# A change to a kernel

A Trainium2 kernel in raw Bass for eight cores. Each change is traced through the code before it is run; then its result is given, and at the end why.

## The inputs

From the reference program:

~~~python
D_MODEL = 1024
BATCH = 4
SEQ = 4096
DEPTH = 1
GRID_W = 64
HEAD_DIM = 64
N_NA_HEADS = D_MODEL // 128
NA_WIDTH = N_NA_HEADS * HEAD_DIM
WIN_H = 8
WIN_W = 16
N_FOURIER_GROUPS = 4
FOURIER_WIDTH = D_MODEL // 2
FOURIER_GROUP_DIM = FOURIER_WIDTH // N_FOURIER_GROUPS
IN_WIDTH = 3 * NA_WIDTH + FOURIER_WIDTH + 2 * D_MODEL
D_FF = 4 * D_MODEL
N_MOD = 6
EPS = 1e-6
def setup_inputs(seed: int = 0) -> dict:
    key = jax.random.key(seed)
    ks = jax.random.split(key, 18)
    f32 = jnp.float32
    def nrm(k, shape, fan_in):
        return jax.random.normal(k, shape, f32) * (fan_in ** -0.5)
    L = DEPTH
    return {
        "x": jax.random.normal(ks[0], (BATCH, SEQ, D_MODEL), f32),
        "c": jax.random.normal(ks[1], (BATCH, D_MODEL), f32),
        "norm1_w": 1.0 + 0.05 * jax.random.normal(ks[2], (L, D_MODEL), f32),
        "norm2_w": 1.0 + 0.05 * jax.random.normal(ks[3], (L, D_MODEL), f32),
        "w_ada": nrm(ks[4], (L, D_MODEL, N_MOD * D_MODEL), D_MODEL) * 0.5,
        "b_ada": 0.02 * jax.random.normal(ks[5], (L, N_MOD * D_MODEL), f32),
        "w_in": nrm(ks[6], (L, D_MODEL, IN_WIDTH), D_MODEL),
        "b_in": 0.02 * jax.random.normal(ks[7], (L, IN_WIDTH), f32),
        "q_norm_w": 1.0 + 0.05 * jax.random.normal(ks[8], (L, HEAD_DIM), f32),
        "k_norm_w": 1.0 + 0.05 * jax.random.normal(ks[9], (L, HEAD_DIM), f32),
        "rpb": 0.1 * jax.random.normal(ks[10], (L, N_NA_HEADS, 2 * WIN_H - 1, 2 * WIN_W - 1), f32),
        "w_na_out": nrm(ks[11], (L, NA_WIDTH, D_MODEL), NA_WIDTH),
        "w_fn_out": nrm(ks[12], (L, FOURIER_WIDTH, D_MODEL), FOURIER_WIDTH),
        "b_fn_out": 0.02 * jax.random.normal(ks[13], (L, D_MODEL), f32),
        "w_o": nrm(ks[14], (L, D_MODEL, D_MODEL), D_MODEL),
        "w_mlp_in": nrm(ks[15], (L, D_MODEL, D_FF), D_MODEL),
        "w_mlp_out": nrm(ks[16], (L, D_FF, D_MODEL), D_FF),
    }
~~~

## The kernel

This version passes the check below. Parts that the changes do not touch are left out, as marked.

~~~python
import contextlib
import numpy as np
import ml_dtypes
import concourse.bass as bass
import concourse.mybir as mybir
from concourse.bass_utils import run_bass_kernel_spmd
F32 = mybir.dt.float32
BF16 = mybir.dt.bfloat16
AF = mybir.ActivationFunctionType
ALU = mybir.AluOpType
AX = mybir.AxisListType
EPS = 1e-6
KB = 1024
ARENA_BYTES = 206 * KB
NEG = -30000.0
LAG = 2
BT_PARTS = (((0, 0, 256), (256, 384, 256)), ((0, 128, 128), (128, 384, 384)), ((0, 256, 640),))
BT_HEAD = 896
ZORD = [0, 32] + list(range(1, 32))
def phase_a_steps():
    qkv = [(kind, idx) for idx in range(4) for kind in "qkv"]
    fold = [x for i in range(8) for x in (qkv[i], ("w", i))] + [("b", 0)] + qkv[8:]
    last = ["q0", "k0", "v0", "q1", "k1", "v1", "q2", "k2", "m0", "q3", "k3", "v2", "K0", "K1", "V0", "K2", "K3", "m1",
            "V1", "v3"]
    groups = [["q0", "q1", "q2", "k0", "q3", "k1", "v0", "k2", "v1", "k3", "v2", "v3"],
              [kind + str(idx) for kind, idx in fold], [kind + str(idx) for kind, idx in qkv], last]
    order = [(g, name) for g, names in enumerate(groups) for name in names]
    base = [[g for g, _ in order].index(i) for i in range(4)]
    inject = {}
    def put(i, *what):
        inject.setdefault(i, []).append(what)
    for g, pairs in enumerate([((0, 2), (4, 3)), ((0, 4), (9, 5)), ((0, 6), (4, 7)), ((0, 8), (7, 9), (13, 10))]):
        for at, q in pairs:
            i = base[g] + at
            put(i, "S", 2 * q)
            put(i + 1, "S", 2 * q + 1)
            put(i + 2, "L", q)
            put(i + 3, "D", q)
            if q <= 8:
                put(i + 5, "B", q, 0)
                put(i + 7, "B", q, 1)
    for h in range(8):
        put(base[2] + 3 + 2 * h, "E", h)
    steps = [("B", 0, 0), ("B", 0, 1), ("B", 1, 0), ("B", 1, 1)]
    pend, seen, j = {}, set(), 0
    for p in range(len(order) + LAG):
        steps += inject.get(p, [])
        if p < len(order):
            g, name = order[p]
            o = 4 if name[0] in "KV" else g
            kind, idx = name[0].lower(), int(name[1])
            steps.append(("P", p, kind, idx, o, j if kind in "qk" else -1, o not in seen))
            seen.add(o)
            if kind in "qk":
                pend[p] = j
                j += 1
        if p - LAG in pend:
            steps.append(("Q", pend.pop(p - LAG)))
    return steps
def filler():
    fill = [[] for _ in range(129)]
    fill[0].append(("T", 0, 0))
    fill[1].append(("T", 0, 1))
    for M in range(8):
        b = 2 + 11 * M
        if M < 6:
            fill[b + 1].append(("S", 22 + 2 * M))
            fill[b + 4].append(("S", 23 + 2 * M))
            fill[b + 6].append(("L", 11 + M))
            fill[b + 7].append(("D", 11 + M))
        for t, h, at in ((0, 0, 1), (0, 1, 3), (1, 0, 7), (1, 1, 9)):
            fill[b + at].append(("V", M, t, h, 0))
            fill[b + at + 1].append(("V", M, t, h, 1))
        for t, e, at in ((0, 0, 6), (0, 1, 7), (1, 0, 11), (1, 1, 12)):
            fill[b + at].insert(0, ("X", M, t, e))
        if M < 7:
            fill[b + 5].append(("T", M + 1, 0))
            fill[b + 10].append(("T", M + 1, 1))
    for i in range(6):
        fill[8 + 10 * i].append(("m", 2 + i))
# ... lines 81 to 85 left out
def build_program():
    nc = bass.Bass("TRN2", target_bir_lowering=False)
    def din(name, shape, dt=F32):
        return nc.dram_tensor(name, list(shape), dt, kind="ExternalInput").ap()
# ... lines 90 to 105 left out
    out_d = nc.dram_tensor("out", [2048, 1024], F32, kind="ExternalOutput").ap()
    S_d = nc.dram_tensor("scr_rows", [64, 64, 512], BF16, kind="Internal").ap()
# ... lines 108 to 118 left out
    STEPS = phase_a_steps()
    PROJ = [s for s in STEPS if s[0] == "P"]
    NP = len(PROJ)
    QK = [s for s in PROJ if s[5] >= 0]
    NQ = len(QK)
    KJ = [s[5] for s in QK if s[2] == "k"]
    NK = len(KJ)
    EVP = {s[1]: n + 1 for n, s in enumerate(s for s in PROJ if s[5] < 0)}
    FIRST = {kind: min(s[1] for s in PROJ if s[2] == kind) for kind in "qkvwbm"}
    PM = [s[1] for s in PROJ if s[2] == "m"]
    PWB = max(s[1] for s in PROJ if s[2] in "wb")
    ITEMS = [(lp, h) for lp in range(16) for h in range(8)]
    FILL = filler()
    STEPS16 = [(qt, tb) for qt in range(4) for tb in range(4)]
    BEG, END, EVA, EVD = {}, {}, {}, {}
    def use_ends(key, by_act):
        END[key] = len(END) + 1
        if by_act:
            EVA[key] = len(EVA) + 1
        else:
            EVD[key] = len(EVD) + 1
# ... lines 140 to 152 left out
    AT = {n: key for key, n in BEG.items()}
    es = contextlib.ExitStack()
    with es:
        arena = es.enter_context(nc.sbuf_tensor("arena", [128, ARENA_BYTES // 2], BF16))
        PS_all = es.enter_context(nc.psum_tensor("ps_all", [128, 4096], F32))
        def sem(name):
            return es.enter_context(nc.semaphore(name))
        def V(off, shape, dt):
            n = int(np.prod(shape[1:]))
            esz = 2 if dt == BF16 else 4
            off = int(off)
            assert off % 4 == 0 and off + n * esz <= ARENA_BYTES, (off, shape)
            v = arena[0:shape[0], off // 2:(off + n * esz) // 2]
            if dt == F32:
                v = v.bitcast(F32)
            if len(shape) == 3:
                v = v.rearrange("p (a b) -> p a b", a=shape[1])
            elif len(shape) == 4:
                v = v.rearrange("p (a b c) -> p a b c", a=shape[1], b=shape[2])
            return v
        def bank(k):
            return PS_all[:, k * 512:(k + 1) * 512]
        def pair(k):
            return PS_all[:, k * 1024:(k + 1) * 1024]
        def bank_bf(k):
            return bank(k).bitcast(BF16)
        def bc(ap, shape):
            return ap.to_broadcast(list(shape))
# ... lines 181 to 188 left out
        gs1 = V(2368, [128, 8], F32)
        gs2 = V(2400, [128, 8], F32)
        ppx = V(2432, [128, 32], F32)
        sh1, sh2 = ppx[:, 0:8], ppx[:, 16:24]
# ... lines 193 to 203 left out
        hT_own = V(14 * KB, [128, 8, 2048], BF16)
# ... lines 205 to 229 left out
        XC_OFF = [155 * KB, 155 * KB + 2560, 155 * KB + 5120, 187 * KB, 187 * KB + 2560]
# ... lines 231 to 233 left out
        YT = V(80 * KB, [128, 4, 2048], BF16)
# ... lines 235 to 239 left out
        stga = [V(o * KB, [128, 512], F32) for o in (187, 191)]
        stgb = [V(o * KB, [128, 512], F32) for o in (189, 84)]
        mT = V(96 * KB, [128, 8, 2048], BF16)
        sa = [V((62 + i * 2) * KB, [128, 512], F32) for i in range(2)]
        sbg = [V((66 + i * 2) * KB, [128, 512], F32) for i in range(2)]
        t1 = [V((70 + i * 2) * KB, [128, 512], F32) for i in range(2)]
        t2 = [V((74 + i * 2) * KB, [128, 512], F32) for i in range(2)]
        stgo = [V((155 + i * 4) * KB, [128, 1024], F32) for i in range(2)]
        Wo = V(187 * KB, [128, 8, 1024], BF16)
        acc = [V((131 + 4 * g if g < 8 else 62 + 4 * (g - 8) if g < 12 else 80 + 4 * (g - 12)) * KB, [128, 1024], F32)
               for g in range(16)]
        W1q = [V(46 * KB, [128, 8, 1024], BF16), V(96 * KB, [128, 8, 1024], BF16)]
        W2q = [V(163 * KB, [128, 8, 1024], BF16), V(112 * KB, [128, 8, 1024], BF16)]
        stg2 = [V((179 + i * 4) * KB, [128, 1024], F32) for i in range(2)]
        h2T = V(14 * KB, [128, 8, 2048], BF16)
        xs2 = [V(o * KB, [128, 1024], BF16) for o in (128, 78, 203, 6)]
        junk2 = V(4 * KB, [128, 1024], BF16)
        aTq = [V((187 + i * 8) * KB, [128, 8, 512], BF16) for i in range(2)]
        sqf = [V(o * KB, [128, 512], F32) for o in (128, 203)]
        s_cst, s_sm, s_gbc = sem("cst_in"), sem("smalls_in"), sem("gbc_in")
        s_wa, s_sc, s_rep = [sem(f"wada_in{i}") for i in range(4)], sem("silu"), sem("silu_rep")
        s_mod, s_m1, s_vk, s_ak = sem("mod1_mm"), sem("mod1_ready"), sem("dve_own"), sem("act_own")
        s_win = {k: sem(f"w{k}_in") for k in "qrkvw"}
        s_ss, s_lnx = sem("x_ss"), sem("x_ln")
        s_x, s_rst, s_xs = [sem(f"x_in{i}") for i in range(3)], sem("x_rstd"), sem("xs_ready")
        s_tp, s_tpe = sem("tp_done"), sem("hT_ready")
        s_pj, s_pe_ev = sem("proj_done"), sem("proj_out")
        s_sq, s_bn, s_ln, s_rs, s_qk, s_kw = sem("qk_sq"), sem("qk_sum"), sem("qk_ln"), sem("qk_rstd"), sem("qk_normed"), sem("k_weighted")
        s_twb, s_bt, s_bte, s_wa2, s_m2 = sem("twb_in"), [sem(f"btab_in{i}") for i in range(8)], sem("btab_exp"), sem("wada2_in"), sem("mod2_ready")
        s_S, s_ex, s_P, s_PV = sem("scores"), sem("exp"), sem("probs"), sem("pv")
        s_rec, s_fin = sem("att_rec"), sem("att_norm")
        s_mu, s_mA, s_mD = sem("spare_mm"), sem("spare_act"), sem("spare_dve")
        s_x1w, s_xc, s_zB = [sem("x1_out0"), sem("x1_out1")], [sem(f"xc_in{i}") for i in range(5)], sem("z_lower")
        s_wna, s_wg, s_wf, s_wfn = sem("wna_in"), [sem(f"wg_in{i}") for i in range(4)], [sem("wf_in0"), sem("wf_in1")], sem("wfn_ready")
        s_mg, s_sa, s_sb, s_t1, s_t2, s_m = sem("mg_mm"), sem("sig_a"), sem("sig_b"), sem("mg_t1"), sem("mg_t2"), sem("mT_ready")
        s_so, s_wo = [sem("wo_in0"), sem("wo_in1")], sem("wo_ready")
        s_xr, s_C, s_acc = [sem(f"xr_in{i}") for i in range(4)], sem("wo_mm"), sem("acc_x1")
        s_xs2, s_tp2, s_h2 = sem("xs2_ready"), sem("tp2_done"), sem("h2T_ready")
        s_w1 = [sem("w1_in0"), sem("w1_in1")]
        s_st2, s_w2 = [sem("w2_in0"), sem("w2_in1")], sem("w2_ready")
        s_u, s_sqf, s_a, s_d, s_ac2, s_out = sem("up_mm"), sem("up_sq"), sem("up_act"), sem("down_mm"), sem("acc_add"), sem("out_done")
        def spare_free(e, key):
            n = BEG[key]
            if n >= 2:
                old = AT[n - 2]
                if old in EVA:
                    e.wait_ge(s_mA, EVA[old])
                else:
                    e.wait_ge(s_mD, EVD[old])
        def spare(key):
            return bank(6 + BEG[key] % 2)
        def zcols(k1):
            return Zv[:, k1:k1 + 1] if k1 in (0, 32) else Zv[:, k1:65 - k1:64 - 2 * k1]
        def pe_program(e):
            def mod2(out, i):
                if i in (0, 1, 6, 7):
                    for kc in range(8):
                        ins = e.matmul(out, lhsT=screp[:, kc, :], rhs=wada2[:, kc, :], start=(kc == 0), stop=(kc == 7))
                else:
                    for cb in range(4):
                        for kc in range(8):
                            ins = e.matmul(out[:, cb:cb + 1], lhsT=wada2[:, kc, cb * 128:(cb + 1) * 128],
                                           rhs=scb[:, kc:kc + 1], start=(kc == 0), stop=(kc == 7))
                return ins
            def transposes(q, half):
                b = 2 * q + half
                tp = bank_bf(b if b < 4 else 0)
                e.wait_ge(s_xs, 2 * q + 2)
                if b >= 4:
                    e.wait_ge(s_tpe, b)
                for k in range(4):
                    for t in range(2):
                        kc = 4 * half + k
                        ins = e.transpose(out=tp[:, k * 256 + t * 128:k * 256 + (t + 1) * 128],
                                          in_=xs[(2 * q + t) % 4][:, kc * 128:(kc + 1) * 128], identity=ident)
                ins.then_inc(s_tp)
            e.wait_ge(s_cst, 16)
            for q in range(2):
                for half in range(2):
                    transposes(q, half)
            e.wait_ge(s_rep, 1)
            for nb in range(4):
                e.wait_ge(s_wa[nb], 16)
                for cb in range(4):
                    for kc in range(8):
                        ins = e.matmul(bank(7)[:, nb * 4 + cb:nb * 4 + cb + 1],
                                       lhsT=wada_buf[nb][:, kc, cb * 128:(cb + 1) * 128], rhs=scb[:, kc:kc + 1],
                                       start=(kc == 0), stop=(kc == 7))
            ins.then_inc(s_mod)
            for s in STEPS:
                if s[0] == "B":
                    if s[1] >= 2:
                        transposes(s[1], s[2])
                elif s[0] == "P":
                    _, p, kind, idx, o, j, first = s
                    if first:
                        e.wait_ge(s_tpe, 4 * o + 4 if o < 4 else 18)
                    if p >= 6:
                        old = PROJ[p - 6]
                        if old[5] >= 0:
                            e.wait_ge(s_qk, old[5] + 1)
                        else:
                            e.wait_ge(s_pe_ev, EVP[p - 6])
                    if kind in "qkvw" and p == FIRST[kind]:
                        e.wait_ge(s_win[kind], 16 if kind == "q" else 32)
                    if (kind, idx, o) == ("q", 2, 0):
                        e.wait_ge(s_win["r"], 16)
                    out = bank(1 + p % 6)
                    hts = hT_own[:, :, o * 512:(o + 1) * 512] if o < 4 else hTh
                    n = 512 if o < 4 else 256
                    if kind in "qk":
# ... lines 351 to 377 left out
            def scores(it):
                lp, h = ITEMS[it]
                c1, hp = max(lp + 2, 3), h // 2
                if it >= 2:
                    e.wait_ge(s_ex, it)
                for jj in range(4 if lp < 2 else 5):
                    for t in range(2):
                        pr = slice(64 * t, 64 * t + 64)
                        ins = e.matmul(pair(t)[:, jj * 128:(jj + 1) * 128],
                                       lhsT=kT[pr, hp, (c1 - jj) * 128:(c1 - jj + 1) * 128],
                                       rhs=qT[pr, hp, lp * 128:(lp + 1) * 128], start=True, stop=True)
                ins.then_inc(s_S)
            def att_tp(lp):
                key = ("att", lp)
                e.wait_ge(s_fin, 2 * lp + 2)
                spare_free(e, key)
                tpa = spare(key).bitcast(BF16)
                attf = att[lp % 2].rearrange("p a b -> p (a b)")
                for hp in range(4):
                    ins = e.transpose(out=tpa[:, hp * 128:(hp + 1) * 128], in_=attf[:, hp * 128:(hp + 1) * 128],
                                      identity=ident)
                ins.then_inc(s_mu)
# ... lines 400 to 476 left out
            for it in range(32):
                oc, tb = it // 4, it % 4
                kb = 4 * (it % 2)
                cols = slice(tb * 512, (tb + 1) * 512)
                oA = slice(oc * 128, (oc + 1) * 128)
                oG = slice((oc % 2) * 128, (oc % 2 + 1) * 128)
                if it % 8 == 0:
                    e.wait_ge(s_wg[it // 8], 32)
                if it >= 2:
                    e.wait_ge(s_t2, it - 1)
                for kc in range(8):
                    e.matmul(bank(kb), lhsT=WgA[oc // 2][:, kc, oG], rhs=hT_own[:, kc, cols], start=(kc == 0), stop=(kc == 7))
                for kc in range(8):
                    e.matmul(bank(kb + 1), lhsT=WgB[oc // 2][:, kc, oG], rhs=hT_own[:, kc, cols], start=(kc == 0),
                             stop=(kc == 7))
                for hp in range(4):
                    e.matmul(bank(kb + 2), lhsT=Wna[:, hp, oA], rhs=attT[:, hp, cols], start=(hp == 0),
                             stop=(hp == 3))
                for gq in range(4):
                    ins = e.matmul(bank(kb + 3), lhsT=Wfn[:, gq, oA], rhs=YT[:, gq, cols], start=(gq == 0),
                                   stop=(gq == 3))
                ins.then_inc(s_mg)
            def tp2(q):
                e.wait_ge(s_xs2, 2 * q + 2)
                for half in range(2):
                    b = 2 * q + half
                    if b >= 2:
                        e.wait_ge(s_h2, b - 1)
                    for k in range(4):
                        for t in range(2):
                            kc = 4 * half + k
                            ins = e.transpose(out=bank_bf(4 + half)[:, k * 256 + t * 128:k * 256 + (t + 1) * 128],
                                              in_=xs2[(2 * q + t) % 4][:, kc * 128:(kc + 1) * 128], identity=ident)
                    ins.then_inc(s_tp2)
            e.wait_ge(s_t2, 32)
            e.wait_ge(s_m, 32)
            e.wait_ge(s_wo, 8)
            for g in range(16):
                if g >= 2:
                    e.wait_ge(s_acc, g - 1)
                for half in range(2):
                    hc = slice(half * 512, (half + 1) * 512)
                    for oc in range(8):
                        ins = e.matmul(pair(g % 2)[:, hc], lhsT=mT[:, oc, g * 128:(g + 1) * 128], rhs=Wo[:, oc, hc],
                                       start=(oc == 0), stop=(oc == 7))
                ins.then_inc(s_C)
                if g >= 3 and g % 2 == 1:
                    tp2((g - 3) // 2)
            tp2(7)
            def up(i):
                qt, tb = STEPS16[i]
                if tb == 0:
                    e.wait_ge(s_w1[qt % 2], 128 * (qt // 2 + 1))
                for fc in range(8):
                    n = 8 * i + fc
                    if n >= 4:
                        e.wait_ge(s_a, n - 3)
                    for kc in range(8):
                        ins = e.matmul(bank(n % 4), lhsT=W1q[qt % 2][:, kc, fc * 128:(fc + 1) * 128],
                                       rhs=h2T[:, kc, tb * 512:(tb + 1) * 512], start=(kc == 0), stop=(kc == 7))
                    ins.then_inc(s_u)
            def down(i):
                qt, tb = STEPS16[i]
                if tb == 0:
                    e.wait_ge(s_w2, 8 * (qt + 1))
                e.wait_ge(s_a, 8 * (i + 1))
                for tl in range(4):
                    for half in range(2):
                        n = 8 * i + 2 * tl + half
                        if n >= 4:
                            e.wait_ge(s_ac2, n - 3)
                        hc = slice(half * 512, (half + 1) * 512)
                        for fc in range(8):
                            ins = e.matmul(bank(4 + n % 4), lhsT=aTq[i % 2][:, fc, tl * 128:(tl + 1) * 128],
                                           rhs=W2q[qt % 2][:, fc, hc], start=(fc == 0), stop=(fc == 7))
                        ins.then_inc(s_d)
            e.wait_ge(s_acc, 16)
            e.wait_ge(s_h2, 16)
            up(0)
            for i in range(16):
                if i + 1 < 16:
                    up(i + 1)
                down(i)
        def act_program(e):
            own = 0
            def square(n):
                e.wait_ge(s_x[n % 3], 16 * (n // 3 + 1))
                e.activation(out=junk, in_=xin[n % 3], func=AF.Square, accum_out=stat[:, n:n + 1]).then_inc(s_ss)
            def rnorm(q):
                st = stat[:, 2 * q:2 * q + 2]
                e.wait_ge(s_ss, 2 * q + 2)
                e.activation(out=st, in_=st, func=AF.Ln, scale=1.0, bias=eps1k).then_inc(s_lnx)
                e.wait_ge(s_lnx, q + 1)
                e.activation(out=st, in_=st, func=AF.Exp, scale=-0.5).then_inc(s_rst)
            e.wait_ge(s_sm, 16)
            e.activation(out=sc_sb, in_=c_sb, func=AF.Silu).then_inc(s_sc)
            e.wait_ge(s_vk, 1)
            for q in range(2):
                for n in (2 * q, 2 * q + 1):
                    if n >= 1:
                        e.wait_ge(s_ss, n)
                    square(n)
                rnorm(q)
            for s in STEPS:
                if s[0] == "S":
                    e.wait_ge(s_ss, s[1])
                    square(s[1])
                elif s[0] == "L":
                    rnorm(s[1])
                elif s[0] == "P" and s[5] >= 0:
                    p, j = s[1], s[5]
                    n = 512 if s[4] < 4 else 256
                    bcol = s[3] + (4 if s[2] == "k" else 0)
                    e.wait_ge(s_pj, p + 1)
                    if j >= 3:
                        e.wait_ge(s_bn, j - 2)
                    e.activation(out=sq[j % 3][:, 0:n], in_=bank(1 + p % 6)[:, 0:n], func=AF.Square,
                                 bias=bin_pp[:, bcol:bcol + 1], scale=1.0).then_inc(s_sq)
                elif s[0] == "Q":
                    j = s[1]
# ... lines 597 to 599 left out
                    if j >= 2:
                        e.wait_ge(s_qk, j - 1)
                    e.activation(out=rs, in_=bank(7)[:, 0:n], func=AF.Ln, scale=1.0, bias=eps64).then_inc(s_ln)
                    e.wait_ge(s_ln, j + 1)
                    e.activation(out=rs, in_=rs, func=AF.Exp, scale=-0.5).then_inc(s_rs)
                elif s[0] == "E":
                    h = s[1]
                    e.wait_ge(s_bt[h], 16)
                    e.activation(out=btab[:, h, :], in_=btab[:, h, :], func=AF.Exp).then_inc(s_bte)
            def exp(it):
                nk = 512 if it < 16 else 640
                e.wait_ge(s_S, it // 2 + 1)
                if it >= 3:
                    e.wait_ge(s_P, it - 2)
                e.activation(out=tmpS[it % 3][:, 0:nk], in_=pair(it % 2)[:, 0:nk], func=AF.Exp).then_inc(s_ex)
            def fill(f):
                if f[0] == "S":
# ... lines 617 to 620 left out
                elif f[0] == "V" and f[4] == 1:
                    _, M, t, h, _ = f
                    e.wait_ge(s_mu, END[f[:4]])
                    if M >= 1:
                        e.wait_ge(s_mu, END[("X", M - 1, t, 1)])
                    e.activation(out=Vb[2 * t + h], in_=spare(f[:4]), func=AF.Copy).then_inc(s_mA)
                elif f[0] == "X" and f[3] == 1:
                    _, M, t, _ = f
                    e.wait_ge(s_mu, END[f])
                    if M >= 1:
                        e.wait_ge(s_x1w[t], 32 * M)
                    e.activation(out=X1b[t][:, 1, :], in_=spare(f), func=AF.Copy).then_inc(s_mA)
                elif f[0] == "Z":
                    k1 = f[1]
# ... lines 635 to 637 left out
                    if k1 == 0:
                        e.wait_ge(s_PV, 96)
                    e.activation(out=zcols(k1)[64:128], in_=zin[64:128, 1, 0:w], func=AF.Copy).then_inc(s_zB)
            e.wait_ge(s_qk, NQ)
            exp(0)
# ... lines 643 to 650 left out
            for it in range(32):
                oc, kb, st = it // 4, 4 * (it % 2), it % 2
                e.wait_ge(s_mg, it + 1)
                if it >= 2:
                    e.wait_ge(s_t2, it - 1)
                e.activation(out=sa[st], in_=bank(kb), func=AF.Sigmoid, bias=bin_pp[:, 16 + oc:17 + oc],
                             scale=1.0).then_inc(s_sa)
                e.activation(out=sbg[st], in_=bank(kb + 1), func=AF.Sigmoid, bias=bin_pp[:, 24 + oc:25 + oc],
                             scale=1.0).then_inc(s_sb)
            e.wait_ge(s_wo, 8)
            for g in range(16):
                st = stat[:, 40 + g:41 + g]
                e.wait_ge(s_acc, g + 1)
                e.activation(out=junk2, in_=acc[g], func=AF.Square, accum_out=st).then_inc(s_ak)
                own += 1
                e.wait_ge(s_ak, own)
                e.activation(out=st, in_=st, func=AF.Ln, scale=1.0, bias=eps1k).then_inc(s_ak)
                own += 1
                e.wait_ge(s_ak, own)
                e.activation(out=st, in_=st, func=AF.Exp, scale=-0.5).then_inc(s_ak)
                own += 1
                e.wait_ge(s_ak, own)
                if g >= 4:
                    e.wait_ge(s_tp2, 2 * ((g - 4) // 2) + 2)
                e.activation(out=xs2[g % 4], in_=acc[g], func=AF.Copy, scale=st).then_inc(s_xs2)
            for n in range(128):
                e.wait_ge(s_u, n + 1)
                if n >= 2:
                    e.wait_ge(s_a, n - 1)
                e.activation(out=sqf[n % 2], in_=bank(n % 4), func=AF.Square).then_inc(s_sqf)
        def dve_program(e):
            own = 0
# ... lines 683 to 694 left out
            def scale_x(q):
                e.wait_ge(s_rst, q + 1)
                if q >= 11:
                    e.wait_ge(s_mu, END[("T", q - 11, 1)])
                elif q >= 2:
                    e.wait_ge(s_tp, 2 * (q - 2) + 2)
                for n in (2 * q, 2 * q + 1):
                    e.tensor_scalar(out=xs[n % 4], in0=xin[n % 3], scalar1=stat[:, n:n + 1], scalar2=None,
                                    op0=ALU.mult).then_inc(s_xs)
# ... lines 704 to 708 left out
            e.wait_ge(s_vk, own)
            e.scalar_tensor_tensor(out=gs1, in0=ppx[:, 8:16], scalar=1.0, in1=n1w32, op0=ALU.add,
                                   op1=ALU.mult).then_inc(s_m1)
            e.wait_ge(s_m1, 1)
            def mod2(out, i, signal):
                sec, half = (4 + i) // 2, (4 + i) % 2
                if sec in (2, 5):
                    dst = (gate1_bc if sec == 2 else gate2_bc)[:, half * 512:(half + 1) * 512]
                    if i == 0:
                        e.wait_ge(s_gbc, 32)
                    e.tensor_tensor(out=dst, in0=out, in1=dst, op=ALU.add).then_inc(signal)
                else:
                    c0 = (sec - 1) * 8 + half * 4
                    e.tensor_tensor(out=ppx[:, c0:c0 + 4], in0=out[:, 0:4],
                                    in1=bada_pp[:, sec * 8 + half * 4:sec * 8 + half * 4 + 4], op=ALU.add).then_inc(signal)
            for s in STEPS:
                if s[0] == "D":
                    scale_x(s[1])
                elif s[0] == "B":
                    _, q, half = s
                    b = 2 * q + half
                    dst = hT_own[:, :, q * 256:(q + 1) * 256] if q < 8 else hTh
                    e.wait_ge(s_tp, b + 1)
                    for k in range(4):
                        kc = 4 * half + k
                        tp = bank_bf(b if b < 4 else 0)
                        ins = e.tensor_scalar(out=dst[:, kc, :], in0=tp[:, k * 256:(k + 1) * 256],
                                              scalar1=gs1[:, kc:kc + 1], scalar2=sh1[:, kc:kc + 1], op0=ALU.mult,
                                              op1=ALU.add)
                    ins.then_inc(s_tpe)
                elif s[0] == "P":
                    _, p, kind, idx, o, j, first = s
                    k = 1 + p % 6
                    if kind in "qk":
                        continue
                    e.wait_ge(s_pj, p + 1)
                    if kind == "v":
# ... lines 746 to 768 left out
            def probs(it):
                lp, h = ITEMS[it]
                e.wait_ge(s_ex, it + 1)
                if it < 8:
                    e.wait_ge(s_bte, h + 1)
                if it >= 4:
                    e.wait_ge(s_PV, it - 3)
                for a, b, nk in BT_PARTS[min(lp, 2)]:
                    ins = e.tensor_tensor(out=Pb[it % 4][:, a:a + nk], in0=tmpS[it % 3][:, a:a + nk],
                                          in1=btab[:, h, b:b + nk], op=ALU.mult)
                ins.then_inc(s_P)
            def att_rec(lp, half):
                hs = slice(half * 4, half * 4 + 4)
                e.wait_ge(s_PV, 8 * lp + 4 * half + 4)
                if lp >= 2:
                    e.wait_ge(s_fin, 2 * lp - 2)
                e.reciprocal(out=rec[lp % 2][:, hs], in_=Ops[half][:, :, 64]).then_inc(s_rec)
            def att_norm(lp, half):
                hs = slice(half * 4, half * 4 + 4)
                e.wait_ge(s_rec, 2 * lp + half + 1)
                if lp >= 2 and half == 0:
                    e.wait_ge(s_mu, END[("att", lp - 2)])
                e.tensor_tensor(out=att[lp % 2][:, hs, :], in0=Ops[half][:, :, 0:64],
                                in1=bc(rec[lp % 2][:, hs].unsqueeze(2), [128, 4, 64]), op=ALU.mult).then_inc(s_fin)
            def att_out(lp):
                key = ("att", lp)
                e.wait_ge(s_mu, END[key])
                e.tensor_tensor(out=attT[:, :, lp * 128:(lp + 1) * 128],
                                in0=spare(key).bitcast(BF16)[:, 0:512].rearrange("p (a b) -> p a b", a=4),
                                in1=bc(bin_pp[:, 8:12].unsqueeze(2), [128, 4, 128]), op=ALU.add).then_inc(s_mD)
# ... lines 799 to 862 left out
            for it in range(32):
                oc, kb, st = it // 4, 4 * (it % 2), it % 2
                e.wait_ge(s_sa, it + 1)
                if it >= 2:
                    e.wait_ge(s_m, it - 1)
                e.tensor_tensor(out=t1[st], in0=bank(kb + 2), in1=sa[st], op=ALU.mult).then_inc(s_t1)
                e.wait_ge(s_sb, it + 1)
                e.scalar_tensor_tensor(out=t2[st].rearrange("p (l c) -> p l c", l=8),
                                       in0=bank(kb + 3).rearrange("p (c l) -> p l c", l=8),
                                       scalar=bfn_pp[:, oc:oc + 1], in1=sbg[st].rearrange("p (l c) -> p l c", l=8),
                                       op0=ALU.add, op1=ALU.mult).then_inc(s_t2)
            e.wait_ge(s_m2, 1)
            def h2(q):
                for half in range(2):
                    b = 2 * q + half
                    e.wait_ge(s_tp2, b + 1)
                    for k in range(4):
                        kc = 4 * half + k
                        ins = e.tensor_scalar(out=h2T[:, kc, q * 256:(q + 1) * 256],
                                              in0=bank_bf(4 + half)[:, k * 256:(k + 1) * 256],
                                              scalar1=gs2[:, kc:kc + 1], scalar2=sh2[:, kc:kc + 1], op0=ALU.mult,
                                              op1=ALU.add)
                    ins.then_inc(s_h2)
            for g in range(16):
                e.wait_ge(s_C, g + 1)
                e.wait_ge(s_xr[g % 4], 16 * (g // 4 + 1))
                e.tensor_tensor(out=acc[g], in0=pair(g % 2), in1=acc[g], op=ALU.add).then_inc(s_acc)
                if g >= 3 and g % 2 == 1:
                    h2((g - 3) // 2)
            h2(7)
            def relu2(i):
                if i >= 2:
                    e.wait_ge(s_d, 8 * (i - 1))
                for fc in range(8):
                    n = 8 * i + fc
                    e.wait_ge(s_sqf, n + 1)
                    e.scalar_tensor_tensor(out=aTq[i % 2][:, fc, :], in0=bank(n % 4), scalar=0.0, in1=sqf[n % 2],
                                           op0=ALU.is_gt, op1=ALU.mult).then_inc(s_a)
            relu2(0)
            for i in range(16):
                if i + 1 < 16:
                    relu2(i + 1)
                qt, tb = STEPS16[i]
                for tl in range(4):
                    for half in range(2):
                        n, g = 8 * i + 2 * tl + half, 4 * tb + tl
                        hc = slice(half * 512, (half + 1) * 512)
                        e.wait_ge(s_d, n + 1)
                        if qt >= 1 and tl == 0 and half == 0:
                            e.wait_ge(s_ac2, 8 * (i - 4) + 8)
                        e.tensor_tensor(out=acc[g][:, hc], in0=bank(4 + n % 4), in1=acc[g][:, hc], op=ALU.add).then_inc(s_ac2)
        def pool_program(e):
            for nb in range(4):
                e.dma_start(out=wada_buf[nb], in_=wada_v[:, :, nb * 512:(nb + 1) * 512]).then_inc(s_wa[nb], 16)
            for i in range(2):
                e.dma_start(out=Wqkv[0][:, :, 256 * i:256 * i + 256],
                            in_=win_v[:, :, 256 * i:256 * i + 256]).then_inc(s_win["qr"[i]], 16)
            for i, kind in ((1, "k"), (2, "v")):
                for hf in range(2):
                    ks = slice(4 * hf, 4 * hf + 4)
                    e.dma_start(out=Wqkv[i][:, ks, :], in_=win_v[:, ks, i * 512:(i + 1) * 512]).then_inc(s_win[kind], 16)
            def wada2_in(i):
                e.dma_start(out=wada2, in_=wada_v[:, :, (4 + i) * 512:(5 + i) * 512]).then_inc(s_wa2, 16)
            for s in STEPS:
                if s[0] == "P":
                    p = s[1]
                    if p == 4:
                        e.wait_ge(s_pj, 4)
                        for hf in range(2):
                            gs = slice(2 * hf, 2 * hf + 2)
                            e.dma_start(out=wuT[:, gs, :], in_=wuT_v[:, gs, :]).then_inc(s_win["w"], 16)
                    elif p in (16, 20):
                        e.wait_ge(s_pj, p)
# ... lines 936 to 972 left out
            for it in range(32):
                e.wait_ge(s_t1, it + 1)
                e.wait_ge(s_t2, it + 1)
                e.tensor_tensor(out=mT[:, it // 4, (it % 4) * 512:(it % 4 + 1) * 512], in0=t1[it % 2], in1=t2[it % 2],
                                op=ALU.add).then_inc(s_m)
                if it % 3 == 2 and nwo < 8:
                    e.wait_ge(s_so[nwo % 2], 16 * (nwo // 2 + 1))
                    e.tensor_tensor(out=Wo[:, nwo, :], in0=stgo[nwo % 2], in1=gate1_bc, op=ALU.mult).then_inc(s_wo)
                    nwo += 1
            def w1(qt):
                for kc in range(8):
                    e.dma_start(out=W1q[qt % 2][:, kc, :],
                                in_=w1_v[:, kc, qt * 1024:(qt + 1) * 1024]).then_inc(s_w1[qt % 2], 16)
            def w2(qt, fc):
                i = qt * 8 + fc
                e.wait_ge(s_st2[i % 2], 16 * (i // 2 + 1))
                e.tensor_tensor(out=W2q[qt % 2][:, fc, :], in0=stg2[i % 2], in1=gate2_bc, op=ALU.mult).then_inc(s_w2)
            e.wait_ge(s_mg, 32)
            e.wait_ge(s_xr[3], 16)
            w1(0)
            for fc in range(8):
                w2(0, fc)
            e.wait_ge(s_C, 16)
            for qt in range(1, 4):
                if qt >= 2:
                    e.wait_ge(s_u, 32 * (qt - 1))
                w1(qt)
                if qt >= 2:
                    e.wait_ge(s_d, 32 * (qt - 1))
                for fc in range(8):
                    w2(qt, fc)
        def sp_program(e):
            e.dma_start(out=smalls, in_=smalls_d).then_inc(s_sm, 16)
            e.dma_start(out=cst, in_=cst_d).then_inc(s_cst, 16)
            def x_in(n):
                if n >= 3:
                    e.wait_ge(s_xs, n - 2)
                src = x_d[n * 128:(n + 1) * 128, :] if n < 18 else xcol_v[n - 18]
                e.dma_start(out=xin[n % 3], in_=src).then_inc(s_x[n % 3], 16)
            for n in range(18):
                if n == 4:
                    e.wait_ge(s_win["q"], 16)
                x_in(n)
            e.dma_start(out=gate1_bc, in_=bada_d[:, 2048:3072].partition_broadcast(128)).then_inc(s_gbc, 16)
            e.dma_start(out=gate2_bc, in_=bada_d[:, 5120:6144].partition_broadcast(128)).then_inc(s_gbc, 16)
            for n in range(18, 24):
                x_in(n)
            def rows_out(M, t):
                e.wait_ge(s_mD, EVD[("X", M, t, 0)])
                e.wait_ge(s_mA, EVA[("X", M, t, 1)])
                for c in range(2):
                    e.dma_start(out=S_d[:, 2 * M + t + 16 * c::32, :],
                                in_=X1b[t][64 * c:64 * c + 64]).then_inc(s_x1w[t], 16)
            def wfn_in(r):
                if r >= 2:
                    e.wait_ge(s_wfn, r - 1)
                cs = slice((r % 2) * 512, (r % 2 + 1) * 512)
                e.dma_start(out=stga[r % 2], in_=wfna_v[:, r // 2, cs]).then_inc(s_wf[r % 2], 16)
                e.dma_start(out=stgb[r % 2], in_=wfnb_v[:, r // 2, cs]).then_inc(s_wf[r % 2], 16)
            def cols_in(c):
                i = c % 5
                if c >= 5:
                    e.wait_ge(s_mu, END[("Z", 2 * (c - 5) + 1)])
                e.dma_start(out=Xc[i], in_=S_v[2 * c:2 * c + 2].rearrange("k p c -> p k c")).then_inc(s_xc[i], 16)
                e.dma_start(out=Tc[i].rearrange("p a b -> p (a b)"), in_=tw_d[c]).then_inc(s_xc[i], 16)
# ... lines 1038 to 1055 left out
            e.wait_ge(s_mu, END[("Z", ZORD[-1])])
            for i in range(8):
                if i >= 2:
                    e.wait_ge(s_wo, i - 1)
                e.dma_start(out=stgo[i % 2], in_=wo_v[:, i, :]).then_inc(s_so[i % 2], 16)
            def w2_in(i):
                if i >= 2:
                    e.wait_ge(s_w2, i - 1)
                e.dma_start(out=stg2[i % 2], in_=w2_v[:, i, :]).then_inc(s_st2[i % 2], 16)
            e.wait_ge(s_mg, 32)
            e.wait_ge(s_m, 32)
            e.wait_ge(s_wo, 8)
            for g in range(16):
                if g >= 4:
                    e.wait_ge(s_acc, g - 3)
                e.dma_start(out=acc[g], in_=x_d[g * 128:(g + 1) * 128, :]).then_inc(s_xr[g % 4], 16)
                if g % 2 == 1:
                    w2_in(g // 2)
            for i in range(8, 32):
                w2_in(i)
            for n in range(48, 64):
                e.wait_ge(s_ac2, 2 * n + 2)
                e.dma_start(out=out_d[(n - 48) * 128:(n - 47) * 128, :], in_=acc[n - 48]).then_inc(s_out, 16)
            e.wait_ge(s_out, 16 * 16)
        with nc.Block() as block:
            @block.tensor
            def _(e):
                pe_program(e)
            @block.scalar
            def _(e):
                act_program(e)
            @block.vector
            def _(e):
                dve_program(e)
            @block.gpsimd
            def _(e):
                pool_program(e)
            @block.sync
            def _(e):
                sp_program(e)
    return nc
def _rows(hf):
    return np.arange(64) if hf == 0 else np.arange(63, -1, -1)
def _bias_tables(rpb, hf):
    R = _rows(hf)
# ... lines 1101 to 1105 left out
    cidx = np.clip(kcol[:, None] - qcol[None, :] + 15, 0, 30)
    for n, (lp, m) in enumerate([(0, m) for m in range(6, 2, -1)] + [(2, m) for m in range(4, -6, -1)]):
        for a in range(2):
            e = m % 2
# ... lines 1110 to 1117 left out
_DFT_CACHE = {}
def _dft_tables(hf):
    if hf in _DFT_CACHE:
        return _DFT_CACHE[hf]
    R = _rows(hf)
# ... lines 1123 to 1131 left out
    scale = 1.0 / np.sqrt(4096.0 * 128.0)
# ... lines 1133 to 1152 left out
def _pp(v, n):
    return np.ascontiguousarray(np.asarray(v, np.float32).reshape(n, 128).T)
_NC_CACHE = {}
def make_in_maps(inputs):
# ... lines 1157 to 1183 left out
    qkw = np.stack([np.tile(f("q_norm_w")[0], 2), np.tile(f("k_norm_w")[0], 2)], axis=1)
    btabs = [_bias_tables(rpb, hf) for hf in range(2)]
    in_maps = []
    for core in range(8):
        b, hf = core // 2, core % 2
        R = _rows(hf)
# ... lines 1190 to 1202 left out
def assemble(results, dtype=np.float32):
    out = np.empty((4, 4096, 1024), dtype)
    for core in range(8):
        b, hf = core // 2, core % 2
        R = _rows(hf)[:32]
        o = np.asarray(results[core]["out"]).reshape(32, 64, 1024)
        out[b].reshape(64, 64, 1024)[R] = o
    return out
def kernel(**inputs):
    if "nc" not in _NC_CACHE:
        _NC_CACHE["nc"] = build_program()
    nc = _NC_CACHE["nc"]
    in_maps = make_in_maps(inputs)
    res = run_bass_kernel_spmd(nc, in_maps, core_ids=list(range(8)))
    return assemble(res.results)
~~~

## The check

Each version is built for the chip and then run in the instruction-level simulator with its race detector on. The run must end, and the outputs must be finite and agree with the reference within bounds. A version can fail by a data race, a semaphore race, a deadlock, NaN or inf, wrong values, a read of memory that it has not written, or a refusal by the build. The simulator fills memory that was never written with NaN and refuses most reads of bytes that still belong to an earlier tile. The race detector takes semaphore waits and drains, with what follows from them, as order. Queue order serves between TensorE's matmuls and transposes, except in the row-tile case below; on another engine it does not order a compute instruction's write after an earlier compute instruction's read, whatever the distance. It also counts as data races, when nothing orders them, two engines on one PSUM bank and 32-partition quadrant, reads included; two matmuls from different row tiles of one tiling mode into one bank and quadrant; and two Pool instructions in which different Q7 cores both read or both write the same 16 partitions, the cores being counted from each operand's start partition. A wait on an engine's compute instruction covers its earlier compute instructions. Most reads of SBUF or PSUM bytes last written under another tensor's name are refused, padding included.

## Change 1, to the kernel above

~~~diff
--- before.py
+++ after.py
@@ -29,18 +29,24 @@
     inject = {}
     def put(i, *what):
         inject.setdefault(i, []).append(what)
-    for g, pairs in enumerate([((0, 2), (4, 3)), ((0, 4), (9, 5)), ((0, 6), (4, 7)), ((0, 8), (7, 9), (13, 10))]):
-        for at, q in pairs:
-            i = base[g] + at
-            put(i, "S", 2 * q)
-            put(i + 1, "S", 2 * q + 1)
-            put(i + 2, "L", q)
-            put(i + 3, "D", q)
-            if q <= 8:
-                put(i + 5, "B", q, 0)
-                put(i + 7, "B", q, 1)
+    cost = {"w": 0.2, "b": 0.2, "K": 0.5, "V": 0.5}
+    at = [0]
+    for _, name in order:
+        at.append(at[-1] + cost.get(name[0], 1))
+    def ahead(t):
+        return max(1, next(i for i, u in enumerate(at) if u >= min(t, at[-1])))
+    halo = next(i for i, (_, name) in enumerate(order) if name == "K0")
+    due = [(q, at[base[q // 2]] - 2 - 5 * (1 - q % 2)) for q in range(2, 8)] + [(8, at[halo] - 2), (9, at[-1] - 4.5), (10, at[-1])]
+    for q, t in due:
+        put(ahead(t - 7.5), "S", 2 * q)
+        put(ahead(t - 6.5), "S", 2 * q + 1)
+        put(ahead(t - 5), "L", q)
+        put(ahead(t - 4.2), "D", q)
+        if q <= 8:
+            put(ahead(t - 1.5), "B", q, 0)
+            put(ahead(t), "B", q, 1)
     for h in range(8):
-        put(base[2] + 3 + 2 * h, "E", h)
+        put(base[2] - 3 + 3 * h, "E", h)
     steps = [("B", 0, 0), ("B", 0, 1), ("B", 1, 0), ("B", 1, 1)]
     pend, seen, j = {}, set(), 0
     for p in range(len(order) + LAG):
@@ -246,8 +252,8 @@
         t2 = [V((74 + i * 2) * KB, [128, 512], F32) for i in range(2)]
         stgo = [V((155 + i * 4) * KB, [128, 1024], F32) for i in range(2)]
         Wo = V(187 * KB, [128, 8, 1024], BF16)
-        acc = [V((131 + 4 * g if g < 8 else 62 + 4 * (g - 8) if g < 12 else 80 + 4 * (g - 12)) * KB, [128, 1024], F32)
-               for g in range(16)]
+        acc = [V(o * KB, [128, 1024], F32)
+               for o in [155, 159] + list(range(131, 155, 4)) + list(range(62, 78, 4)) + list(range(80, 96, 4))]
         W1q = [V(46 * KB, [128, 8, 1024], BF16), V(96 * KB, [128, 8, 1024], BF16)]
         W2q = [V(163 * KB, [128, 8, 1024], BF16), V(112 * KB, [128, 8, 1024], BF16)]
         stg2 = [V((179 + i * 4) * KB, [128, 1024], F32) for i in range(2)]
@@ -255,14 +261,14 @@
         xs2 = [V(o * KB, [128, 1024], BF16) for o in (128, 78, 203, 6)]
         junk2 = V(4 * KB, [128, 1024], BF16)
         aTq = [V((187 + i * 8) * KB, [128, 8, 512], BF16) for i in range(2)]
-        sqf = [V(o * KB, [128, 512], F32) for o in (128, 203)]
+        sqf = [V(o * KB, [128, 512], F32) for o in (128, 78)]
         s_cst, s_sm, s_gbc = sem("cst_in"), sem("smalls_in"), sem("gbc_in")
         s_wa, s_sc, s_rep = [sem(f"wada_in{i}") for i in range(4)], sem("silu"), sem("silu_rep")
         s_mod, s_m1, s_vk, s_ak = sem("mod1_mm"), sem("mod1_ready"), sem("dve_own"), sem("act_own")
         s_win = {k: sem(f"w{k}_in") for k in "qrkvw"}
         s_ss, s_lnx = sem("x_ss"), sem("x_ln")
         s_x, s_rst, s_xs = [sem(f"x_in{i}") for i in range(3)], sem("x_rstd"), sem("xs_ready")
-        s_tp, s_tpe = sem("tp_done"), sem("hT_ready")
+        s_tp, s_tpe, s_tpa = sem("tp_done"), sem("hT_ready"), sem("hT_ready_act")
         s_pj, s_pe_ev = sem("proj_done"), sem("proj_out")
         s_sq, s_bn, s_ln, s_rs, s_qk, s_kw = sem("qk_sq"), sem("qk_sum"), sem("qk_ln"), sem("qk_rstd"), sem("qk_normed"), sem("k_weighted")
         s_twb, s_bt, s_bte, s_wa2, s_m2 = sem("twb_in"), [sem(f"btab_in{i}") for i in range(8)], sem("btab_exp"), sem("wada2_in"), sem("mod2_ready")
@@ -306,7 +312,7 @@
                 tp = bank_bf(b if b < 4 else 0)
                 e.wait_ge(s_xs, 2 * q + 2)
                 if b >= 4:
-                    e.wait_ge(s_tpe, b)
+                    e.wait_ge(s_tpe, b - 2)
                 for k in range(4):
                     for t in range(2):
                         kc = 4 * half + k
@@ -333,7 +339,9 @@
                 elif s[0] == "P":
                     _, p, kind, idx, o, j, first = s
                     if first:
-                        e.wait_ge(s_tpe, 4 * o + 4 if o < 4 else 18)
+                        e.wait_ge(s_tpe, 4 * o + 2 if o < 4 else 16)
+                        if o == 0:
+                            e.wait_ge(s_tpa, 1)
                     if p >= 6:
                         old = PROJ[p - 6]
                         if old[5] >= 0:
@@ -508,10 +516,11 @@
                             ins = e.transpose(out=bank_bf(4 + half)[:, k * 256 + t * 128:k * 256 + (t + 1) * 128],
                                               in_=xs2[(2 * q + t) % 4][:, kc * 128:(kc + 1) * 128], identity=ident)
                     ins.then_inc(s_tp2)
-            e.wait_ge(s_t2, 32)
-            e.wait_ge(s_m, 32)
+            e.wait_ge(s_t2, 31)
             e.wait_ge(s_wo, 8)
             for g in range(16):
+                if g % 4 == 0:
+                    e.wait_ge(s_m, 29 + g // 4)
                 if g >= 2:
                     e.wait_ge(s_acc, g - 1)
                 for half in range(2):
@@ -520,17 +529,22 @@
                         ins = e.matmul(pair(g % 2)[:, hc], lhsT=mT[:, oc, g * 128:(g + 1) * 128], rhs=Wo[:, oc, hc],
                                        start=(oc == 0), stop=(oc == 7))
                 ins.then_inc(s_C)
+                if g == 3:
+                    e.wait_ge(s_t2, 32)
                 if g >= 3 and g % 2 == 1:
                     tp2((g - 3) // 2)
-            tp2(7)
             def up(i):
                 qt, tb = STEPS16[i]
                 if tb == 0:
                     e.wait_ge(s_w1[qt % 2], 128 * (qt // 2 + 1))
+                if qt == 0:
+                    e.wait_ge(s_h2, 4 * tb + 4)
                 for fc in range(8):
                     n = 8 * i + fc
                     if n >= 4:
                         e.wait_ge(s_a, n - 3)
+                    else:
+                        e.wait_ge(s_acc, 15 + n // 2)
                     for kc in range(8):
                         ins = e.matmul(bank(n % 4), lhsT=W1q[qt % 2][:, kc, fc * 128:(fc + 1) * 128],
                                        rhs=h2T[:, kc, tb * 512:(tb + 1) * 512], start=(kc == 0), stop=(kc == 7))
@@ -550,12 +564,13 @@
                             ins = e.matmul(bank(4 + n % 4), lhsT=aTq[i % 2][:, fc, tl * 128:(tl + 1) * 128],
                                            rhs=W2q[qt % 2][:, fc, hc], start=(fc == 0), stop=(fc == 7))
                         ins.then_inc(s_d)
-            e.wait_ge(s_acc, 16)
-            e.wait_ge(s_h2, 16)
             up(0)
+            tp2(7)
             for i in range(16):
                 if i + 1 < 16:
                     up(i + 1)
+                if i == 0:
+                    e.wait_ge(s_h2, 16)
                 down(i)
         def act_program(e):
             own = 0
@@ -577,6 +592,13 @@
                         e.wait_ge(s_ss, n)
                     square(n)
                 rnorm(q)
+            e.wait_ge(s_m1, 1)
+            for q in range(2):
+                for kc in range(4, 8):
+                    ins = e.activation(out=hT_own[:, kc, q * 256:(q + 1) * 256],
+                                       in_=bank_bf(2 * q + 1)[:, (kc - 4) * 256:(kc - 3) * 256], func=AF.Identity,
+                                       scale=gs1[:, kc:kc + 1], bias=sh1[:, kc:kc + 1])
+            ins.then_inc(s_tpa)
             for s in STEPS:
                 if s[0] == "S":
                     e.wait_ge(s_ss, s[1])
@@ -729,6 +751,8 @@
                     b = 2 * q + half
                     dst = hT_own[:, :, q * 256:(q + 1) * 256] if q < 8 else hTh
                     e.wait_ge(s_tp, b + 1)
+                    if b in (1, 3):
+                        continue
                     for k in range(4):
                         kc = 4 * half + k
                         tp = bank_bf(b if b < 4 else 0)
@@ -889,7 +913,6 @@
                 e.tensor_tensor(out=acc[g], in0=pair(g % 2), in1=acc[g], op=ALU.add).then_inc(s_acc)
                 if g >= 3 and g % 2 == 1:
                     h2((g - 3) // 2)
-            h2(7)
             def relu2(i):
                 if i >= 2:
                     e.wait_ge(s_d, 8 * (i - 1))
@@ -899,6 +922,7 @@
                     e.scalar_tensor_tensor(out=aTq[i % 2][:, fc, :], in0=bank(n % 4), scalar=0.0, in1=sqf[n % 2],
                                            op0=ALU.is_gt, op1=ALU.mult).then_inc(s_a)
             relu2(0)
+            h2(7)
             for i in range(16):
                 if i + 1 < 16:
                     relu2(i + 1)
@@ -1011,7 +1035,7 @@
                 e.dma_start(out=xin[n % 3], in_=src).then_inc(s_x[n % 3], 16)
             for n in range(18):
                 if n == 4:
-                    e.wait_ge(s_win["q"], 16)
+                    e.wait_ge(s_wa[3], 16)
                 x_in(n)
             e.dma_start(out=gate1_bc, in_=bada_d[:, 2048:3072].partition_broadcast(128)).then_inc(s_gbc, 16)
             e.dma_start(out=gate2_bc, in_=bada_d[:, 5120:6144].partition_broadcast(128)).then_inc(s_gbc, 16)
@@ -1062,13 +1086,15 @@
                 if i >= 2:
                     e.wait_ge(s_w2, i - 1)
                 e.dma_start(out=stg2[i % 2], in_=w2_v[:, i, :]).then_inc(s_st2[i % 2], 16)
-            e.wait_ge(s_mg, 32)
-            e.wait_ge(s_m, 32)
             e.wait_ge(s_wo, 8)
             for g in range(16):
+                if g == 8:
+                    e.wait_ge(s_m, 32)
                 if g >= 4:
                     e.wait_ge(s_acc, g - 3)
                 e.dma_start(out=acc[g], in_=x_d[g * 128:(g + 1) * 128, :]).then_inc(s_xr[g % 4], 16)
+                if g == 1:
+                    e.wait_ge(s_mg, 32)
                 if g % 2 == 1:
                     w2_in(g // 2)
             for i in range(8, 32):
~~~

### Trace

1. The hunks, in order.
- `phase_a_steps`: S/L/D/B injection points come from a cost model; `E` moves to `base[2] - 3 + 3 * h`.
- `acc`: slots 0 and 1 at 155/159 KB, 2–7 at 131–151, 8–11 at 62–74, 12–15 at 80–92.
- `sqf[1]`: 203 to 78 KB.
- New semaphore `s_tpa`; PE thresholds on `s_tpe` drop by 2.
- PE output projection: `s_t2` 31, `s_m` per four tiles, `s_t2` 32 at g = 3.
- PE: `tp2(7)` moves after `up(0)`; `up` gets waits on `s_h2` and `s_acc`; `s_h2` 16 goes before `down(0)`.
- ACT: eight Identity activations write `hT_own`, then `s_tpa`.
- DVE: b = 1, 3 skipped; `h2(7)` goes after `relu2(0)`.
- SP: at n = 4 waits `s_wa[3]`; `s_m` 32 moves to g = 8 and `s_mg` 32 to g = 1, between its `acc` load and `w2_in(0)`.

2. Injection schedule. Group sizes are 12, 21, 12, 20, so bases are 0, 12, 33, 45 with times 0, 12, 25.8, 37.8; `K0` is index 57 at 49.8 and the end is 54.8 at index 65. Due times for q = 2..10: 5, 10, 18.8, 23.8, 30.8, 35.8, 47.8, 50.3, 54.8.
- q = 2: S, S, L, D all at 1 (clamped, in put order), B at 4 and 5.
- q = 3: S 3, 4; L 5; D 6; B 9, 10.
- q = 4: S 12, 13; L 15; D 17; B 21, 23.
- q = 5: S 19, 21; L 23; D 25; B 30, 31.
- q = 6: S 31, 32; L 33; D 34; B 37, 38.
- q = 7: S 36, 37; L 38; D 39; B 42, 43.
- q = 8: S 48, 49; L 50; D 51; B 54, 55.
- q = 9: S 50, 51; L 53; D 54. q = 10: S 55, 56; L 57; D 59.

Float rounding can move an exact hit by one index. The largest index is 59, below the 67 trips, so nothing is lost.

3. Can this order deadlock? `square(n)` needs `x_in(n)`, which waits `s_xs >= n - 2`, the scaling of tile n − 3. So S(2q+1) needs D(q−1). S7 at 4 follows D2 at 1; S11 at 21 follows D4 at 17; S13 at 32 follows D5 at 25. S19 shares index 51 with D8, but D8 is put first and its L8 is at 50. S21 at 56 follows D9 at 54. `scale_x(q)` also waits `s_tp` for `2 * (q - 2) + 2`: D4 at 17 needs B(2,1) at 5, D6 at 34 needs B(4,1) at 23, D10 at 59 needs B(8,1) at 55. Each dependency points backward in the common list. S indices stay ascending, so `e.wait_ge(s_ss, s[1])` keeps its meaning.

4. First uses of each hT block: o = 1 at 12 needs B through (3,1) at 10; o = 2 at 33 needs (5,1) at 31 or 32; o = 3 at 45 needs (7,1) at 43; the halo at 57 needs (8,1) at 55. All are earlier.

5. `s_tpe` counting. DVE executes `if b in (1, 3): continue`, so b = 0 gives 1, b = 2 gives 2, and b >= 4 gives b − 1. PE at b = 4 waits 2; at b = 5 it waits 3, which is b = 4 evacuated from bank 0. First use of o waits 4o + 2: for o = 1, b = 7 yields 6. The halo has b = 17 and 16. These agree. A left-out line waiting on the old total of 18 cannot be ruled out; none is printed.

6. The new ACT reads. ACT waits only `s_m1` before reading banks 1 and 3. Can it read before the transposes finish? `s_m1` comes from DVE's `gs1` instruction, whose input `ppx[:, 8:16]` derives from bank 7, filled by the matmuls ending in `s_mod`. PE issues all four transposes before those matmuls, and the check lets a wait on an engine's compute instruction cover its earlier compute instructions. DVE's `s_mod` wait lies in partly left-out lines, yet reading that bank requires it. `sh1` is the same `ppx`, finished before `gs1`.

The operands are a bf16 PSUM source, bf16 SBUF output, and fp32 [128,1] scale and bias. ScalarE may read PSUM at any dtype, as the Trainium skill's PSUM page states. Block `(kc - 4) * 256` of bank 2q+1 is where half 1 put kc. DVE meanwhile reads banks 0 and 2 only, so no bank is shared. Projections p = 0 and 2 write banks 1 and 3; PE waits `s_tpa` 1 first, whose increment is on the last activation (q = 1, kc = 7). Closed.

7. Does ACT stalling on `s_m1` form a cycle? `s_m1` needs silu (already issued), the wada DMAs and the first transposes, which need rnorm(0) and rnorm(1), both earlier on ACT. SP's wait on `s_wa[3]` at n = 4 depends only on a Pool DMA that leads its queue. No cycle.

8. `E` moves from 36 to 30 for h = 0. It waits `s_bt[0]`, whose DMA is left out. With ACT held at 30, PE can still run to p = 35, since p = 36 is the first to need the QK result of p = 30. Only an unseen DMA waiting for more than that would stall; no guess is made.

9. `acc` overlays. Slots 0 and 1 lie on `stgo` (155–163 KB). SP passes `s_wo` 8 first, so Pool has read all eight pieces. Slots 2–7 and `stg2` are written after `s_mg` 32. Slots 8–11 cover `sa`, `sbg`, `t1`, `t2`; SP waits `s_m` 32 at g = 8, and Pool's last add follows `s_t1` and `s_t2`, hence DVE's reads of `sa` and `sbg`. Slots 12–15 cover `YT`, last read by PE before `s_mg` 32. Could `stg2` or slots 2–7 cover something Pool still reads for it = 31? Its printed operands are `t1`, `t2`, `mT` and by then no `Wo` work, so no.

10. SP/Pool progress: Pool waits `s_xr[3]` 16, from g = 3, issued before `w2_in(2)` at g = 5 needs `s_w2` 1. g = 7 increments the same semaphore only after `s_acc` 4, which needs the g = 3 load consumed. Fine.

11. Output projection. Tile g reads mT column block g//4, completed at it = 28 + g//4; `29 + g // 4` is exact. `s_t2` 31 means it = 30 left banks 0–3, ACT's reads included through `s_sa` and `s_sb`. it = 31 uses banks 4–7; of these, 4 and 5 are first rewritten by `tp2(0)` and 6 and 7 by `down(0)`, both after the `s_t2` 32 wait at g = 3. `junk2` still waits `s_wo` 8.

12. `up(0)`: n = 0, 1 wait `s_acc` 15 (g = 14, banks 0–1); n = 2, 3 wait 16 (g = 15, banks 2–3). `s_h2` 4 covers columns 0–511; tb = 3 waits 16. n = 4 waits `s_a` 1 from `relu2(0)`, which DVE reaches before `h2(7)`. Then `tp2(7)` needs `s_h2` 13 and 14, given by `h2(6)`; `h2(7)` needs `tp2(7)`, which precedes `up(1)`. `up(1)` at n = 12 needs `s_a` 9 from `relu2(1)`, after `h2(7)`. No cycle. `down(0)` waits `s_h2` 16 before banks 4 and 5.

13. `sqf` at 128 and 78 KB equals `xs2[0]` and `xs2[1]`, last read by `tp2(6)` (tiles 12, 13) at g = 15, before `up(0)`; ACT waits `s_u` 1. `tp2(7)` reads tiles 14, 15 at 203 and 6 KB, which are now untouched. `sqf[1]` ends at 80 KB, exactly where slot 12 begins. `aTq` covers `Wo`, read out by then. DVE's later `acc` adds follow `s_d`, hence PE's `s_acc` 16 and the ACT reads behind `s_xs2`.

14. Weighing: no printed line leads to a failure. The riskiest new access is ACT reading banks 1 and 3 behind `s_m1` alone, closed by PE issue order before `s_mod` and by `s_tpa`. What remains uncertain is the left-out waits on `s_tpe` and the source of `s_bt`. The forecast is that the version passes.

Verdict before the run: it passes the check (chance of passing: 86 in 100).

### Result

The version passed the check.

## Why change 1 passed

A near version deadlocked:

~~~text
DeadlockException: Deadlock detected!
simulate(): machine quiescent with 5 timeline(s) still parked — deadlock:
  Core 0: ACT waits for an instruction of its own.
  Core 0: ACT is stuck at I-7434 (EventSemaphore, just before kernel.py:579): x_ss (Sem118) is 19 and must be >= 20. ACT I-7436 (Activation, kernel.py:579) would add 1, but comes 2 instructions after this wait, on the same engine; 14 more instructions would add to it.
[cut]
~~~

From that version to this one:

~~~diff
--- before.py
+++ after.py
@@ -37,5 +37,5 @@
         return max(1, next(i for i, u in enumerate(at) if u >= min(t, at[-1])))
     halo = next(i for i, (_, name) in enumerate(order) if name == "K0")
-    due = [(q, at[base[q // 2]] - 2 - 5 * (1 - q % 2)) for q in range(2, 8)] + [(8, at[halo] - 2), (9, at[-1]), (10, at[-1])]
+    due = [(q, at[base[q // 2]] - 2 - 5 * (1 - q % 2)) for q in range(2, 8)] + [(8, at[halo] - 2), (9, at[-1] - 4.5), (10, at[-1])]
     for q, t in due:
         put(ahead(t - 7.5), "S", 2 * q)
~~~

The easiest break is the injection table: tile squares must reach ACT in ascending order, because `e.wait_ge(s_ss, s[1])` counts earlier squares, each adding 1. That rule comes from the code; ACT issues in order.

Here `(9, at[-1] - 4.5)` gives due time 50.3, so S18 and S19 land at 50 and 51. `(10, at[-1])` gives 54.8, so S20 and S21 land at 55 and 56. The order is 18, 19, 20, 21.

The near version had `(9, at[-1])`, so both q = 9 and q = 10 were due at 54.8. `ahead(47.3)` is 55 and `ahead(48.3)` is 56 for both. `put` runs by q, giving S18, S20 at 55 and S19, S21 at 56. ACT then reaches S20 after squares 0 to 18, a count of 19, and waits for 20. That is the message: "x_ss (Sem118) is 19 and must be >= 20". The named increment, 2 instructions later, is likely S20's own activation, behind this wait and the `s_x` wait. The 14 more are S19, S21 and the 12 squares of the filler (22 to 33).

The near version was not run on a chip, but the same in-order wait would never be met there.

The trace in hindsight. Step 3 decided it: "S indices stay ascending", together with step 2's table, whose S indices recount correctly. That is the property the near version broke, though the trace did not single out q = 9 and q = 10 as the tight pair.

Step 8's "PE can still run to p = 35" rests on left-out lines: `LAG` puts the Q step of p = 30 at trip 32, and the PE waits for it are not printed. If PE sums the squares of p = 30 there, it needs ACT's square, which comes after the held `E`, and it stops at trip 32. Step 6's link from `s_mod` through `ppx` to `gs1` also rests on left-out DVE lines.

The pass settles, for the simulator, the doubts about an old total of 18 on `s_tpe` and the source of `s_bt`.

To carry over. When a schedule is generated from due times, list the resulting order on each in-order engine and check that any wait counting earlier steps by index still sees them ascending, above all where two items share one due time.
